# Transformer trunk with gated feed-forwards, attention mixers and seven-product matrix multiplication

A Trainium2 kernel in Tile, and a series of changes to it. Each change is traced through the code, then its result is given.

The activations `x` stay in SBUF as eight [128, 512] slices of one tile, and `ffn` adds gated feed-forward results to them while the two mixers handle attention. Matrix products use pairs of rounded and residual operands, and most feed-forward blocks are formed from seven half-size products that accumulate in PSUM banks "A", "B" and "D". A `Stream` holds the slots in program order; a slot of `Seven` issues its matmuls and queues its evacuations with `st.later`, under a step number, and `step` runs all callbacks of one number in list order. `copied`, `c11`, `c22`, `c12` and `c21` read the banks on ScalarE and VectorE and build the `gu` tiles, which share three slots of the tag "e". Dependencies follow the order in which the code issues the accesses, so the list order decides what each callback finds.

## The inputs

The reference program's inputs, by name, type and shape:

~~~text
x: float32 [1, 512, 1024]
ffn_pre_norm: float32 [2, 1024]
ffn_pre_w_gate: float32 [2, 1024, 2816]
ffn_pre_w_up: float32 [2, 1024, 2816]
ffn_pre_w_down: float32 [2, 2816, 1024]
mix_norm: float32 [2, 1024]
ffn_post_norm: float32 [2, 1024]
ffn_post_w_gate: float32 [2, 1024, 2816]
ffn_post_w_up: float32 [2, 1024, 2816]
ffn_post_w_down: float32 [2, 2816, 1024]
even_w_in: float32 [1, 1024, 2560]
even_w_out: float32 [1, 1024, 1024]
gmlp_ln_g: float32 [1, 8, 64]
gmlp_ln_b: float32 [1, 8, 64]
gmlp_w_s: float32 [1, 8, 128, 128]
gmlp_b_s: float32 [1, 8, 128]
odd_w_in: float32 [1, 1024, 3072]
odd_w_out: float32 [1, 1024, 1024]
diff_lambda_q1: float32 [1, 64]
diff_lambda_k1: float32 [1, 64]
diff_lambda_q2: float32 [1, 64]
diff_lambda_k2: float32 [1, 64]
diff_subln_g: float32 [1, 128]
final_norm: float32 [1024]
~~~

## The kernel

This version passes the check below. Parts that the changes do not touch are left out, as marked.

~~~python
import math
from contextlib import ExitStack
import numpy as np
import concourse.bass as bass
import concourse.tile as tile
from concourse import mybir
from concourse.masks import make_identity
from concourse._compat import with_exitstack
F32 = mybir.dt.float32
F32R = mybir.dt.float32r
I32 = mybir.dt.int32
AF = mybir.ActivationFunctionType
OP = mybir.AluOpType
AX = mybir.AxisListType
P = 128
T = 512
D = 1024
KT = D // P
TT = T // P
FF = 2816
NF = FF // P
HF = NF // 2
EPS = 1e-6
BIG = 3.0e38
LAMBDA_INIT = 0.8 - 0.6 * math.exp(-0.3 * 1)
@with_exitstack
def trunk_kernel(ctx: ExitStack, tc: tile.TileContext, a, out):
    nc = tc.nc
    const = ctx.enter_context(tc.tile_pool(name="const", bufs=1))
    act = ctx.enter_context(tc.tile_pool(name="act", bufs=1))
    sm = ctx.enter_context(tc.tile_pool(name="sm", bufs=2))
    ps = ctx.enter_context(tc.tile_pool(name="ps", bufs=8, space=bass.MemoryType.PSUM))
    def bank(name):
        return ps.tile([P, 512], F32, name=name, tag="bank")
    BUFS = {"r2": 28, "h": 19, "tmp": 7, "row": 4}
    def t2k(tag, name, dt=F32):
        return act.tile([P, T], dt, name=name, tag=tag, bufs=BUFS[tag])
    def tmp(name, dt=F32):
        return t2k("tmp", name, dt)
    def w4(name, dt=F32):
        return act.tile([P, 2, T], dt, name=name, tag="w4", bufs=14)
    EB = 3
    EV = (2, 4, 5)
    EV0 = (5, 9, 10)
    OD = (3, 4, 6, 7, 9, 10)
    class Item:
        def __init__(self, loads, raw, pre=None, frees=1, free_pre=0, ahead=0, post=None):
            self.loads, self.raw, self.pre, self.frees, self.free_pre = loads, raw, pre, frees, free_pre
            self.ahead, self.post = ahead, post
    class Stream:
        def __init__(self):
            self.slots, self.items, self.pend = [], [], {}
            self.tokens, self.need, self.loaded, self.live = [], [], 0, 0
            self.pres, self.halves, self.cur, self.mids = 0, [], 0, []
            self.raws = 2
            self.rounded, self.moved = [], []
            self.behind = None
        def item(self, it):
            self.items.append(it)
            if not it.loads:
                self.need.append(len(self.tokens))
                return
            at = len(self.tokens) - it.ahead
            self.tokens[at:at] = it.loads
            self.need = [n + len(it.loads) if n > at else n for n in self.need]
            self.need.append(max(self.need[-1:] + [at + len(it.loads)]))
        def add(self, items, fn, dense=False, raws=2, ahead=3):
            first = len(self.items)
            for it in items:
                self.item(it)
            self.slots.append((first, len(self.items), fn, dense, raws, ahead))
        def later(self, n, fn, front=False):
            fns = self.pend.setdefault(self.cur + n, [])
            fns.insert(0 if front else len(fns), fn)
        def load(self, must, may):
            must = self.need[min(must, len(self.items)) - 1] if must else 0
            may = self.need[min(may, len(self.items)) - 1]
            while self.loaded < must or (self.loaded < may and self.live < self.raws):
                self.moved.append(self.tokens[self.loaded]())
                self.loaded += 1
                self.live += 1
        def pre_to(self, n):
            while self.pres < min(n, len(self.items)):
                it = self.items[self.pres]
                self.load(self.pres + 1, self.pres + 1)
                self.pres += 1
                if it.pre:
                    it.pre()
                self.live -= it.free_pre
# ... lines 90 to 126 left out
        def step(self):
            self.cur += 1
            mids, self.mids = self.mids, []
            for aux in self.pend.pop(self.cur, []) + mids:
                aux()
        def drain(self):
            while self.pend or self.mids:
                self.step()
    st = Stream()
    def chunk(*srcs, mixed=None):
        keep = {}
        def load():
            t = w4("w_raw").rearrange("p n t -> p (n t)")
            o = 0
            if mixed:
                v = t.rearrange("p (e q c) -> p e q c", q=2, c=mixed)
                for q, s in enumerate(srcs):
                    done = nc.sync.dma_start(v[:, :, q], s.rearrange("p (e c) -> p e c", c=mixed))
                keep["raw"] = t
                return done
            for s in srcs:
                done = nc.sync.dma_start(t[:, o:o + s.shape[1]], s)
                o += s.shape[1]
            keep["raw"] = t[:, :o]
            return done
        return Item([load], lambda: keep["raw"])
    def mm3(o, sh, sl, mh, ml, first, last):
        nc.tensor.matmul(o, sh, mh, start=first, stop=False)
        nc.tensor.matmul(o, sh, ml, start=False, stop=False)
        nc.tensor.matmul(o, sl, mh, start=False, stop=last)
    gains = const.tile([P, 7, KT], F32, name="gains")
    nc.scalar.dma_start(gains, a["gains"])
    xs = act.tile([P, KT, T], F32, name="x")
# ... lines 160 to 162 left out
    nc.sync.dma_start(x[0], a["xT"][0])
    for q, s in enumerate(cuts):
        for c in range(2):
            (nc.sync if q + c else nc.scalar).dma_start(first_raws[c][:, s], a["gu0"][0, c][:, s])
# ... lines 167 to 173 left out
    for n in range(2):
        nc.tensor.matmul(pw, warm[:, :P], warm, start=True, stop=True)
    neg_gains = const.tile([P, 7, KT], F32, name="neg_gains")
    nc.vector.tensor_scalar(neg_gains, gains, -1.0, None, op0=OP.mult)
    ident = const.tile([P, P], F32, name="ident")
    make_identity(nc, ident)
    eps1 = const.tile([P, 1], F32, name="eps1")
    nc.vector.memset(eps1, EPS)
    ones1 = const.tile([P, 1], F32, name="ones1")
    nc.vector.memset(ones1, 1.0)
    def rsqrt(dst, src, scale, n, plus=EPS):
        v, y, a, b = [sm.tile([P, n], F32, name=f"rs{i}") if n <= 32 else tmp(f"rs{i}") for i in range(4)]
# ... lines 186 to 196 left out
    class Norm:
        def __init__(self, idx):
            self.idx = idx
            self.hi, self.lo = {}, {}
            self.acc = self.row = None
        def gain(self, k):
            return gains[:, self.idx, k:k + 1]
        def split(self, k):
            g = self.gain(k)
            hi, lo = t2k("r2", "xh", F32R), t2k("r2", "xl", F32R)
            nc.scalar.activation(hi, x[k], AF.Copy, scale=g)
            self.rest_of = nc.vector.scalar_tensor_tensor(lo, x[k], g, hi.bitcast(F32), op0=OP.mult, op1=OP.subtract)
            self.hi[k], self.lo[k] = hi, lo
        def square(self, k):
# ... lines 211 to 214 left out
            nc.scalar.activation(sq, x[k], AF.Square)
            if not new:
                nc.vector.tensor_add(self.acc, self.acc, sq)
        def feed(self, k):
            self.split(k)
            self.square(k)
        def sums(self):
            pc = bank("pc")
            for t in range(TT):
                nc.tensor.matmul(pc[:, t:t + 1], self.acc[:, t * P:(t + 1) * P], ones1, start=True, stop=True)
            self.col = sm.tile([P, TT], F32, name="rcol", bufs=2)
            self.root = rsqrt(self.col, pc[:, :TT], 1.0 / D, TT)
        def spread(self):
            self.row = bcast_row(self.col, "R")
        def finish_soon(self, wait=1, gap=1):
            self.ready = st.cur + wait + gap
            st.later(wait, self.sums)
            st.later(wait + gap, self.spread)
    LO, HI = slice(0, 256), slice(256, 512)
    KLO, KHI = (0, 1, 2, 3), (4, 5, 6, 7)
    ORDER = (0, 4, 1, 5, 2, 6, 3, 7)
    class SevenNorm(Norm):
        def __init__(self, idx):
            super().__init__(idx)
            self.xt, self.rest = {}, {}
        def halves(self, t, src):
            nc.scalar.activation(t[:, 0], src, AF.Copy)
            nc.vector.tensor_sub(t[:, 1], src, t[:, 0].bitcast(F32))
        def whole(self, p):
            k, q = KLO[p], KHI[p]
            for c, i, s in ((1, k, LO), (2, q, LO), (3, q, HI)):
                self.xt[c, p] = (self.hi[i][:, s], self.lo[i][:, s])
        def sums_for(self, p):
            k, q = KLO[p], KHI[p]
            n, nq = neg_gains[:, self.idx, k:k + 1], neg_gains[:, self.idx, q:q + 1]
            ta, tb = tmp("x17"), tmp("x26")
            x1, x7, b22, x6 = ta[:, LO], ta[:, HI], tb[:, LO], tb[:, HI]
            if p % 2 == 0:
                self.x4 = tmp("x4")
            x4 = self.x4[:, (LO, HI)[p % 2]]
            new = {c: t2k("r2", f"xt{c}", F32R).rearrange("p (n t) -> p n t", n=2) for c in (5, 6, 7)}
            nc.scalar.activation(b22, x[q][:, HI], AF.Copy, scale=self.gain(q))
            nc.vector.tensor_sub(x1, x[k][:, HI], x[k][:, LO])
            nc.vector.scalar_tensor_tensor(x7, x[k][:, HI], n, b22, op0=OP.mult, op1=OP.add)
            nc.vector.scalar_tensor_tensor(x6, x[k][:, LO], n, x7, op0=OP.mult, op1=OP.subtract)
            nc.scalar.activation(new[5][:, 0], x1, AF.Copy, scale=n)
            self.halves(new[6], x6)
            nc.vector.scalar_tensor_tensor(new[5][:, 1], x1, n, new[5][:, 0].bitcast(F32),
                                           op0=OP.mult, op1=OP.subtract)
            self.halves(new[7], x7)
            nc.vector.scalar_tensor_tensor(x4, x[q][:, LO], nq, x6, op0=OP.mult, op1=OP.subtract)
            for c, t in new.items():
                self.xt[c, p] = (t[:, 0], t[:, 1])
            self.rest[p] = x4
        def last_sums(self):
            for p in range(4):
                k = KLO[p]
                t = (self.hi[k][:, HI], self.lo[k][:, HI])
                nc.scalar.activation(t[0], self.rest[p], AF.Copy)
                nc.vector.tensor_sub(t[1], self.rest[p], t[0].bitcast(F32))
                self.xt[4, p] = t
    def bcast_row(col, name, keep_psum=False):
        pr = bank("pr")
        for t in range(TT):
            nc.tensor.transpose(pr[:, t * P:(t + 1) * P], col[:, t:t + 1].to_broadcast([P, P]), ident)
        if keep_psum:
            return pr
        row = t2k("row", name)
        nc.scalar.activation(row, pr, AF.Copy)
        return row
    def split(src, name, tag):
        return split_into(t2k(tag, name + "h", F32R), t2k(tag, name + "l", F32R), src)
    def split_into(hi, lo, src):
        nc.scalar.activation(hi, src, AF.Copy)
        nc.vector.tensor_sub(lo, src, hi.bitcast(F32))
        return hi, lo
    def project(b, w, norm, ks=range(KT)):
        for k in ks:
            s = slice(k * P, (k + 1) * P)
            mm3(b, w[0][:, s], w[1][:, s], norm.hi[k], norm.lo[k], k == 0, k == KT - 1)
    BANK = {1: "A", 6: "A", 7: "A", 4: "A", 2: "B", 5: "D", 3: "D"}
    class Seven:
        def __init__(self, n, order):
            self.n, self.order = n, order
            self.raw, self.bank, self.allocs = {}, {}, []
        def load(self, name, *quarters):
            def go():
                t = self.raw[name] = w4("w_raw").rearrange("p n t -> p (n t)")[:, :2 * self.n * P]
                for i, q in enumerate(quarters):
                    dst, src = self.source(t, *q)
                    if i == 0:
                        nc.sync.dma_start(dst, src)
                    else:
                        nc.gpsimd.dma_start(dst, src, accum_op=OP.add)
            return go
        def item(self, c):
            r = self.raw
            def raw(n):
                return lambda: r[n]
            def add(dst, other):
                return lambda: nc.vector.tensor_add(r[dst], r[dst], r[other])
            if c == 1:
                return Item([self.load("a11", (0, 0))], raw("a11"), frees=0)
            if c == 2:
                known = self.order > 1
                return Item([] if known else [self.load("a12", (0, 1))], raw("a12"), frees=int(known or self.order == 0))
            if c == 3:
                if self.order == 0:
                    return Item([], raw("z"))
                known = self.order == 1
                return Item([] if known else [self.load("a12", (0, 1))], raw("z"), add("z", "a12"), free_pre=int(known))
            if c == 4:
                return Item([self.load("a22", (1, 1))], raw("a22"))
            if c == 5:
                return Item([self.load("z", (1, 0), (1, 1))], raw("z"), frees=0, ahead=1)
            if c == 6:
                def post():
                    dst, s = self.source(r["z"], 0, 1)
                    nc.gpsimd.dma_start(dst, s, accum_op=OP.add)
                return Item([], raw("z"), add("z", "a11"), frees=0, free_pre=1, post=post if self.order == 0 else None)
            return Item([self.load("c", (0, 0), (1, 0))], raw("c"), ahead=1)
        def slot(self, c):
            name, new = BANK[c], c in (1, 2, 5)
            def fn(w):
                if new:
                    self.bank[name] = bank("p" + name)
                b = self.bank[name]
                go = {"skip_group_check": True}
                for p in range(self.n):
                    t = self.moving(c, p)
                    for j in range(2):
                        o = b[:, j * 256:(j + 1) * 256]
                        s = slice((j * self.n + p) * P, (j * self.n + p + 1) * P)
                        nc.tensor.matmul(o, w[0][:, s], t[0], start=new and p + j == 0, stop=False, **go)
                        nc.tensor.matmul(o, w[0][:, s], t[1], start=False, stop=False, **go)
                        nc.tensor.matmul(o, w[1][:, s], t[0], start=False, stop=p == self.n - 1, **go)
                for i, (n, aux) in enumerate(self.after(c)):
                    st.later(n, aux, i == 0 and aux not in self.allocs)
            return fn
        def add(self, c, raws=7):
            st.add([self.item(c)], self.slot(c), dense=True, raws=raws)
    def pair(ap):
        return ap.rearrange("p (g t) -> p g t", g=2)
    PARTS = ((0, 3), (3, 6), (6, 9), (9, HF))
    def ffn(which, norm, feed):
        gu, wd = a[f"gu{which}"], a[f"wd{which}"]
        plain = 1 if which else 2
        H, G = {}, {}
        spare = {}
        def gu_tile():
            return act.tile([P, 2, T], F32, name="gu", tag="e", bufs=3)
        def h_tile(c=None):
            if c not in (2, 4):
                return t2k("h", "h", F32R)
            if c == 2:
                spare["t"] = w4("h", F32R)
            return spare["t"][:, (2, 4).index(c)]
        def seven(s):
            return s < PARTS[-1][0]
        def product_of(f, s=slice(0, T)):
            g = G[f]
            nc.vector.tensor_mul(g[:, 1, s], g[:, 1, s], g[:, 0, s])
        def last(s):
            return any(s == e - 1 for _, e in PARTS)
        def parts(hi, lo, src):
            nc.scalar.activation(hi, src, AF.Copy)
            nc.vector.tensor_sub(lo, src, hi.bitcast(F32))
        def operand(s, c, src):
            t = h_tile(c if last(s) else None).rearrange("p (n t) -> p n t", n=2)
            parts(t[:, 0], t[:, 1], src)
            H[c, s] = (t[:, 0], t[:, 1])
        def operands(s, cs, src):
            hi, lo = h_tile(), h_tile()
            parts(hi, lo, src)
            for c, t in zip(cs, (LO, HI)):
                H[c, s] = (hi[:, t], lo[:, t])
        def whole_split(f):
            H[f] = split(G[f][:, 1], "h", "h")
        def quarter(s, m, half):
            return G[s + m * HF][:, 1, half]
        sums = {}
        def sums_57(s):
            t = tmp("h57")
            nc.vector.tensor_sub(t[:, LO], quarter(s, 0, LO), quarter(s, 0, HI))
            nc.vector.tensor_sub(t[:, HI], quarter(s, 1, HI), quarter(s, 0, HI))
            operands(s, (5, 7), t)
            sums[s] = t
        def sum_6(s):
            t = tmp("h64")
            nc.vector.scalar_tensor_tensor(t[:, LO], quarter(s, 0, LO), -1.0, sums[s][:, HI],
                                           op0=OP.mult, op1=OP.subtract)
            sums[s] = t
        def sum_4(s):
            t = sums[s]
            nc.vector.scalar_tensor_tensor(t[:, HI], quarter(s, 1, LO), -1.0, t[:, LO],
                                           op0=OP.mult, op1=OP.subtract)
        def first_operands(s):
            operand(s, 1, quarter(s, 0, LO))
            sums_57(s)
        def other_operands(s):
            operands(s, (2, 3), G[s + HF][:, 1])
            sum_6(s)
            sum_4(s)
            operands(s, (6, 4), sums[s])
        def behind_tap(s):
            if which and s == plain:
                with tc.issue_after(steps[s + 1].tap.ins):
                    other_operands(s)
            else:
                other_operands(s)
        class Up(Seven):
            def __init__(self, s):
                super().__init__(4, int(last(s)))
                self.s, self.seven = s, seven(s)
                self.late = last(s) and seven(s)
                self.v = {}
                self.allocs = [self.c11, self.c22]
            def source(self, t, m, half):
                return (t.rearrange("p (g c) -> p g c", g=2),
                        gu[self.s + m * HF].rearrange("g p c -> p g c")[:, :, half * T:(half + 1) * T])
            def moving(self, c, p):
                return norm.xt[c, p]
            def after(self, c):
                s = self.s
                if c in (1, 6):
                    return [(1, lambda: self.copied(c))]
                if c == 2:
                    return [(1, self.c11)]
                if c == 7:
                    return [(1, lambda: self.copied(c)), (1, self.c22)]
                if c == 3:
                    if self.late:
                        return [(1, self.c12), (2, lambda: sums_57(s)), (3, self.sixth)]
                    if last(s):
                        return [(1, self.c12), (2, lambda: product_of(s)), (2, lambda: whole_split(s))]
                    return [(1, self.c12), (2, lambda: product_of(s))] + (
                        [(2, lambda: first_operands(s)), (3, lambda: behind_tap(s))] if self.seven
                        else [(3, lambda: whole_split(s))])
                if c == 4:
                    if self.late:
                        return [(1, self.c21), (2, lambda: product_of(s + HF, LO)), (3, self.second),
                                (4, lambda: operand(s, 4, sums[s][:, HI]))]
                    if last(s):
                        return [(1, self.c21), (1, lambda: product_of(s + HF)), (1, lambda: whole_split(s + HF))]
                    return [(1, self.c21), (2, lambda: product_of(s + HF))] + (
                        [] if self.seven else [(3, lambda: whole_split(s + HF))])
                return []
            def copied(self, c):
                v = tmp("v")
                self.tap = nc.scalar.activation(v, self.bank["A"], AF.Copy, scale=-1.0 if c == 7 else 1.0)
                self.v[c] = pair(v)
            def row(self, s):
                return norm.row[:, None, s].to_broadcast([P, 2, s.stop - s.start])
            def c11(self):
                g = G[self.s] = gu_tile()
                nc.vector.tensor_add(g[:, :, LO], self.v[1], pair(self.bank["B"]))
                if self.late:
                    nc.vector.tensor_mul(g[:, :, LO], g[:, :, LO], self.row(LO))
                    self.quarter_done(0, LO)
                    st.later(1, lambda: operand(self.s, 1, quarter(self.s, 0, LO)))
            def quarter_done(self, m, s):
                g = G[self.s + m * HF]
                nc.scalar.activation(g[:, 0, s], g[:, 0, s], AF.Silu)
                product_of(self.s + m * HF, s)
            def c22(self):
                t = G[self.s + HF] = gu_tile()
                g = t[:, :, HI]
                nc.vector.tensor_sub(g, self.v[7], pair(self.bank["D"]))
                nc.vector.tensor_mul(g, g, self.row(HI))
                if self.late:
                    self.quarter_done(1, HI)
                    st.later(1, lambda: operand(self.s, 3, quarter(self.s, 1, HI)))
            def c12(self):
                g = G[self.s]
                nc.vector.tensor_add(g[:, :, HI], self.v[6], pair(self.bank["D"]))
                if self.late:
                    nc.vector.tensor_mul(g[:, :, HI], g[:, :, HI], self.row(HI))
                    self.quarter_done(0, HI)
                else:
                    nc.vector.tensor_mul(g, g, norm.row[:, None].to_broadcast([P, 2, T]))
                    nc.scalar.activation(g[:, 0], g[:, 0], AF.Silu)
            def c21(self):
                g = G[self.s + HF]
                nc.vector.scalar_tensor_tensor(g[:, :, LO], pair(self.bank["A"]), -1.0,
                                               self.row(LO), op0=OP.mult, op1=OP.mult)
                s = LO if self.late else slice(0, T)
                nc.scalar.activation(g[:, 0, s], g[:, 0, s], AF.Silu)
            def sixth(self):
                sum_6(self.s)
                operand(self.s, 6, sums[self.s][:, LO])
            def second(self):
                operand(self.s, 2, quarter(self.s, 1, LO))
                sum_4(self.s)
        class Down(Seven):
            def __init__(self, d, s0, s1):
                super().__init__(s1 - s0, 2)
                self.d, self.s0, self.cols = d, s0, slice(s0 * P, s1 * P)
            def source(self, t, m, half):
                d = self.d + 2 * m
                return (t.rearrange("p (d c) -> p d c", d=2),
                        wd[half, d:d + 2].rearrange("d p c -> p d c")[:, :, self.cols])
            def moving(self, c, p):
                return H[c, self.s0 + p]
            def after(self, c):
                m, half, sign = {1: (0, LO, 1), 2: (0, LO, 1), 5: (1, HI, -1), 6: (0, HI, 1),
                                 7: (1, HI, -1), 3: (0, HI, 1), 4: (1, LO, -1)}[c]
                def go():
                    o = xs[:, self.d + 2 * m:self.d + 2 * m + 2, half]
                    nc.vector.scalar_tensor_tensor(o, pair(self.bank[BANK[c]]), 0.5 * sign, o,
                                                   op0=OP.mult, op1=OP.add)
                return [(1, go)]
        def down(ds, s0, s1):
            n = s1 - s0
            late = (s1 - 1, s1 - 1 + HF)
            def fn(*ws):
                py = {}
                order = [s for s in range(s0, s1)] + [s + HF for s in range(s0, s1)]
                runs = [order] if len(ds) == 1 else [[f for f in order if f not in late], list(late)]
                for r, fs in enumerate(runs):
                    for d, w in zip(ds, ws):
                        if r == 0:
                            py[d] = bank("py")
                        for f in fs:
                            i = (f - s0) if f < HF else n + f - HF - s0
                            s = slice(i * P, (i + 1) * P)
                            mm3(py[d], w[0][:, s], w[1][:, s], *H[f], r == 0 and f == fs[0],
                                r == len(runs) - 1 and f == fs[-1])
                        if r == len(runs) - 1:
                            nc.vector.scalar_tensor_tensor(x[d], py[d], 0.5, x[d], op0=OP.mult, op1=OP.add)
                            feed(d)
                            if which == 2 and d == ORDER[-1]:
                                st.behind = norms[4].rest_of
            return fn
        def down_halves(ds, s0, s1, root):
            n = s1 - s0
            order = [s for s in range(s0, s1)] + [s + HF for s in range(s0, s1)]
            def fn(*ws):
                root(G[s1 - 1 + HF][:1, 0, :1])
                py = {d: bank("py") for d in ds}
                go = {"skip_group_check": True}
                for t in (LO, HI):
                    for j, d in enumerate(ds):
                        w = ws[j // 2]
                        for f in order:
                            i = (f - s0) if f < HF else n + f - HF - s0
                            i += j % 2 * 2 * n
                            s = slice(i * P, (i + 1) * P)
                            hi, lo = H[f]
                            nc.tensor.matmul(py[d][:, t], w[0][:, s], hi[:, t],
                                             start=t == LO and f == order[0], stop=False, **go)
                            nc.tensor.matmul(py[d][:, t], w[0][:, s], lo[:, t], start=False, stop=False, **go)
                            nc.tensor.matmul(py[d][:, t], w[1][:, s], hi[:, t], start=False,
                                             stop=f == order[-1], **go)
                        nc.vector.scalar_tensor_tensor(x[d][:, t], py[d][:, t], 0.5, x[d][:, t],
                                                       op0=OP.mult, op1=OP.add)
                        feed(d, t)
            return fn
        def product(f, pg, pu):
            t = G[f] = gu_tile()
            g, u = t[:, 0], t[:, 1]
            nc.vector.tensor_mul(g, pg, norm.row)
            nc.scalar.activation(g, g, AF.Silu)
            nc.vector.tensor_mul(u, pu, norm.row)
            nc.vector.tensor_mul(u, u, g)
            if f >= HF:
                st.later(1, lambda: first_operands(f - HF))
                st.later(2, lambda: other_operands(f - HF))
        banks = {}
        def x_sums(p):
            if which > 0:
                return norm.sums_for(p)
            with tc.issue_after((st.rounded[p // 2 + 1] if p < 3 else norm.root).ins):
                norm.sums_for(p)
        def squares(n):
            with tc.issue_after(st.rounded[n].ins):
                for k in range(4 * n, 4 * n + 4):
                    norm.square(k)
        def first(wg, wu):
            if which == 0:
                squares(0)
                st.later(1, lambda: squares(1))
                norm.finish_soon(4, 1)
            else:
                norm.finish_soon()
            wait = norm.ready - st.cur
            pg, pu = bank("pg"), bank("pu")
            if which == 0:
                both = ((pg, wg), (pu, wu))
                s = slice(0, P)
                for b, w in both:
                    begun = nc.tensor.matmul(b, w[0][:, s], norm.hi[0], start=True, stop=False)
                with tc.issue_after(begun.ins):
                    for i, m in ((0, norm.lo), (1, norm.hi)):
                        for b, w in both:
                            nc.tensor.matmul(b, w[i][:, s], m[0], start=False, stop=False)
            for ks in [[k] for k in range(1, KT)] if which == 0 else (ORDER[:-1], ORDER[-1:]):
                for b, w in ((pg, wg), (pu, wu)):
                    project(b, w, norm, ks)
            for p in range(4):
                norm.whole(p)
            st.later(wait, lambda: product(0, pg, pu))
            for p in range(4):
                st.later(p + (2 if which == 0 and p == 3 else 1), lambda p=p: x_sums(p))
        def gate(f):
            def fn(w):
                banks[f] = bank("pg")
                project(banks[f], w, norm)
            return fn
        def up(f):
            def fn(w):
                b = bank("pu")
                project(b, w, norm)
                st.later(max(1, norm.ready - st.cur), lambda: product(f, banks[f], b))
                if f == HF + plain - 1:
                    st.later(4 if which else 2, norm.last_sums)
            return fn
        def add(items, fn, raws=7, dense=1, ahead=3):
            st.add(items, fn, dense=dense, raws=raws, ahead=ahead)
        early = 2 if which == 0 else 1
        add([chunk(gu[0, 0]), chunk(gu[0, 1])], first, 5)
        for f in range(plain):
            for f in (f, f + HF):
                if f > 0:
                    add([chunk(gu[f, 0])], gate(f), dense=early)
                    add([chunk(gu[f, 1])], up(f), dense=early)
        steps = [Up(s) for s in range(HF)]
        steps[plain].add(1)
        if which:
            steps[plain].add(2)
        for s0, s1 in PARTS:
            for s in range(max(s0, plain), s1):
                for c in (5, 6, 2, 7, 1, 3, 4) if last(s) else (5, 6, 2, 7, 1, 4, 3):
                    if c == 1:
                        if s + 1 < HF and (s == plain or s > s0):
                            steps[s + 1].add(1)
                    elif c == 2 and which and s == plain:
                        continue
                    elif s == plain or s > s0 or c in (3, 4):
                        steps[s].add(c, 5 if s == HF - 1 else 7)
            if s1 < HF:
# ... lines 655 to 659 left out
            cols = slice(s0 * P, s1 * P)
            if which < 3:
                for ds in [ORDER[:2]] + [(d,) for d in ORDER[2:]]:
                    add([chunk(wd[0, d][:, cols], wd[1, d][:, cols]) for d in ds], down(ds, s0, s1), 5,
                        ahead=2 if which == 2 and ds == ORDER[-1:] else 3)
                continue
            add([chunk(wd[0, d][:, cols], wd[1, d][:, cols]) for d in ORDER[:2]], down(ORDER[:2], s0, s1), 5)
            add([chunk(*[wd[m, d][:, cols] for d in ORDER[i:i + 2] for m in range(2)]) for i in (2, 4, 6)],
                down_halves(ORDER[2:], s0, s1, lambda g: nc.scalar.activation(warm1[:1], g, AF.Sqrt, scale=0.0, bias=eps1[:1])), 5)
    def out_proj(w, halves, hi, lo, norm):
        py = {}
        def mul(d, ws, ks):
            for k in ks:
                s = slice(((d % 2) * 4 + k % 4) * P, ((d % 2) * 4 + k % 4 + 1) * P)
                mm3(py[d], ws[0][:, s], ws[1][:, s], hi[k], lo[k],
                    k == halves[0][0], k == halves[1][-1])
        def done(d):
            nc.vector.tensor_add(x[d], py[d], x[d])
            norm.split(d)
            if d < 4:
                st.later(2, lambda: norm.square(d))
            else:
                norm.square(d)
        def begin(p):
            def fn(ws):
                for d in (2 * p, 2 * p + 1):
                    py[d] = bank("py")
                    mul(d, ws, halves[0])
            return fn
        def end(p):
            def fn(ws):
                for d in (2 * p, 2 * p + 1):
                    mul(d, ws, halves[1])
                    done(d)
            return fn
        def end_early(wa, wb):
# ... lines 696 to 703 left out
            for d in range(4):
                mul(d, (wa, wb)[d // 2], [k for k in halves[1] if k not in done_ks[d]])
                done(d)
        st.add([chunk(w[0, 0])], begin(0))
# ... lines 708 to 713 left out
    mask = const.tile([P, 512], F32, name="mask")
# ... lines 715 to 717 left out
    SWAP = list(range(8, 16)) + list(range(8)) + list(range(16, 32))
    def rope_tables(norm):
        both = []
        for n in range(2):
            t = t2k("row", "rope")
            nc.sync.dma_start(t, a["rope"][:, n])
            nc.gpsimd.tensor_mul(t, t, norm.row)
            both.append(t)
        return both
    HALF = (slice(0, 64), slice(64, P))
    def two(name, dt=F32):
        return w4(name, dt)
    def rotated(pq, tables, place, at_once=False):
        cr, sr = tables
        sw, q = tmp("sw"), tmp("q")
# ... lines 733 to 740 left out
    class Pair:
        def __init__(self):
            self.QS, self.KH, self.KL = [], [], []
        def q(self, q):
            for h in range(2):
                own, other = HALF[h], HALF[1 - h]
                t = t2k("r2", "qs", F32R)
                nc.scalar.activation(t[own], q[own], AF.Copy)
                nc.vector.tensor_sub(t[other], q[own], t[own].bitcast(F32))
                self.QS.append(t)
# ... lines 751 to 755 left out
            def move():
                with tc.issue_after(st.moved[-1].ins):
                    nc.sync.dma_start(u[a].bitcast(F32), t[b].bitcast(F32))
                    nc.sync.dma_start(u[b].bitcast(F32), t[b].bitcast(F32))
                nc.gpsimd.dma_start(t[b].bitcast(F32), t[a].bitcast(F32))
# ... lines 761 to 764 left out
        def scores(self, c, su, o, ebufs):
            nm = sm.tile([P, TT], F32, name="nm")
# ... lines 767 to 780 left out
            all_e = act.tile([P, 10 * P], F32, name="e", tag="e", bufs=ebufs)
# ... lines 782 to 789 left out
            return es
    def transposed(probs, whole=False):
        out_, pts = [], []
        for j in range(TT):
# ... lines 794 to 819 left out
    def attend_tokens(v, pt):
        o = bank("o")
        for j in range(TT):
            for i in range(j, TT):
                s = slice(i * P, (i + 1) * P)
                nc.tensor.matmul(o[:, s], pt[j][:, (i - j) * P:(i - j + 1) * P], v[j], start=i == 0,
                                 stop=i == j, skip_group_check=True)
        return o
    def project_tokens(w, norm, begin, evac):
# ... lines 829 to 844 left out
        for c in range(4):
            st.add([chunk(w[c])], part(c))
    def qk_slots(w, norm, tables, pair, hold, after, soon=False):
        def fn(o):
            def go(ws):
                b = bank("pq")
                project(b, ws, norm)
                def evac():
                    rotated(b, tables(), pair.k if o == 0 else pair.q, o == 0 and soon)
                    if o == 1 and hold:
                        st.later(1, after)
                    elif o == 1:
                        after()
                if hold:
                    st.later(hold - o, evac)
                else:
                    evac()
# ... lines 862 to 864 left out
    def even_mixer(norm, then):
# ... lines 866 to 869 left out
        s2 = sm.tile([P, TT, 8], F32, name="ln_s2", bufs=1)
        rs = sm.tile([P, TT, 8], F32, name="ln_rs", bufs=1)
        def begin():
# ... lines 873 to 883 left out
            ln = sm.tile([P, 2, 4], F32, name="ln", bufs=1)
# ... lines 885 to 887 left out
            bs = act.tile([P, T], F32, name="bs", tag="e", bufs=EB)
# ... lines 889 to 902 left out
        def by_group(g):
            return g.rearrange("p (g d) -> p g d", d=64)
# ... lines 905 to 915 left out
        def center(t):
            g = cen[t]
            mean = sm.tile([P, 8], F32, name="ln_m")
# ... lines 919 to 925 left out
        def finish_gate(t):
            g = cen[t]
            nc.vector.tensor_tensor(by_group(g), by_group(g),
                                    rs[:, t, :, None].to_broadcast([P, 8, 64]), op=OP.mult)
            split_gate(t)
        def split_gate(t):
            gh[t], gl[t] = split(cen[t], "g", "h")
# ... lines 933 to 967 left out
        def begin_values():
            for m in range(4):
                st.later(1 + m, lambda m=m: mix_group(m))
# ... lines 971 to 985 left out
        def attend_half(h, pt):
            o = bank("o")
            for j in range(TT):
                v = box["v"][j][h // 4][:, h % 4].rearrange("p n d -> p (n d)")
                for i, part in enumerate(pt[j] if j < TT - 1 else pt[j][:1]):
                    nc.tensor.matmul(o[:, j * P:], v, part, start=j + i == 0, stop=j == TT - 1)
            return o
        def head(p, pair, h):
            keep = {}
            def s():
                keep["su"] = sm.tile([P, TT], F32, name="su")
# ... lines 997 to 1004 left out
            def t():
                keep["pt"] = transposed(keep["e"])
# ... lines 1007 to 1018 left out
        def pair_slots(p):
            pair = Pair()
            qk_slots(a["eqk"][p], norm, lambda: box["rope"], pair, 0,
                     lambda: [head(p, pair, h) for h in range(2)], p > 0)
# ... lines 1023 to 1030 left out
    def odd_mixer(norm, then):
        mh, ml = {}, {}
        box = {}
        def begin():
# ... lines 1035 to 1040 left out
            ld = sm.tile([P, 2], F32, name="ld", bufs=1)
            nc.vector.tensor_reduce(ld, lp, axis=AX.X, op=OP.add)
            nc.scalar.activation(ld, ld, AF.Exp)
            neg_lam = sm.tile([P, 1], F32, name="neg_lam", bufs=1)
            nc.vector.tensor_sub(neg_lam, ld[:, 1:2], ld[:, 0:1])
            nc.vector.tensor_scalar(neg_lam, neg_lam, -LAMBDA_INIT, None, op0=OP.add)
            sg = sm.tile([P, 1], F32, name="sg", bufs=1)
# ... lines 1048 to 1050 left out
            box["eps"] = sm.tile([P, TT, 8], F32, name="ln_s2", bufs=1)
        def head(h, pair):
            keep = {}
            def s0():
                keep["su"] = sm.tile([P, 2 * TT], F32, name="su2")
                keep["e0"] = pair.scores(0, keep["su"], 0, EB)
            def s1():
                su = keep["su"]
                e0, e1 = keep["e0"], pair.scores(1, su, TT, EB)
                ratio = sm.tile([P, TT], F32, name="su")
# ... lines 1061 to 1066 left out
            def t():
                keep["pt"] = transposed(keep["e0"], True)
            def o():
                o_ = attend_tokens([v[:, (h % 4) * P:(h % 4 + 1) * P] for v in box["v", h // 4]], keep["pt"])
                keep["o"] = t2k("r2", "o")
                nc.scalar.activation(keep["o"], o_, AF.Copy)
                sq = tmp("sq")
                nc.scalar.activation(sq, o_, AF.Square)
                keep["sq"] = sq
            def c():
                ss = sm.tile([P, TT], F32, name="oss")
                nc.vector.tensor_reduce(ss, keep["sq"].rearrange("p (t d) -> p t d", d=P), axis=AX.X, op=OP.add)
                col = sm.tile([P, TT], F32, name="ocol")
                rsqrt(col, ss, 1.0 / P, TT, box["eps"][:, :, h])
                o_ = keep["o"].rearrange("p (t d) -> p t d", d=P)
                nc.vector.tensor_tensor(o_, o_, col[:, :, None].to_broadcast([P, TT, P]), op=OP.mult)
# ... lines 1083 to 1112 left out
            def evac():
                box["v", q] = [t2k("h", "v") for _ in range(TT)]
                for t, v in enumerate(box["v", q]):
                    nc.scalar.activation(v, b[t], AF.Copy, scale=norm.col[:, t:t + 1])
# ... lines 1117 to 1142 left out
    twice = const.tile([P, KT], F32, name="twice")
    nc.vector.tensor_scalar(twice, gains[:, last.idx], 2.0, None, op0=OP.mult)
    def scaled(k, s):
        nc.scalar.activation(x[k][:, s], x[k][:, s], AF.Copy, scale=twice[:, k:k + 1])
    def last_feed(k, s=slice(0, T)):
# ... lines 1148 to 1171 left out
        r, v, y, both = [sm.tile([P, n // P], F32, name=f"rs{i}") for i in range(4)]
# ... lines 1173 to 1217 left out
def _stationary(w):
    n = w.shape[1] // P
    return w.reshape(KT, P, n, P).transpose(2, 1, 0, 3).reshape(n, P, KT * P)
def _two(w0, w1):
    return np.stack([_stationary(w0), _stationary(w1)], 1)
def _moving(w):
    return w.reshape(4, 2, P, 512).transpose(0, 2, 1, 3).reshape(4, P, 1024)
def _pairs(w):
    return w.reshape(2, 4, P, 4, 256).transpose(3, 0, 2, 1, 4).reshape(4, 2, P, 1024)
def _out(w, order):
    v = w.reshape(2, 4, P, 4, 2, P).transpose(3, 0, 2, 4, 1, 5).reshape(4, 2, P, 1024)
    return v[:, order]
def _down(w):
    return w.reshape(2, HF, P, KT, P).transpose(0, 3, 2, 1, 4).reshape(2, KT, P, HF * P)
# ... lines 1232 to 1241 left out
def kernel(**inputs):
# ... lines 1243 to 1271 left out
    for name, v in a.items():
        v = np.ascontiguousarray(v)
        arrays[f"in_{name}"] = v
        aps[name] = nc.dram_tensor(f"in_{name}", v.shape, mybir.dt.from_np(v.dtype), kind="ExternalInput").ap()
    out = nc.dram_tensor("out", (KT, P, T), F32, kind="ExternalOutput").ap()
# ... lines 1277 to 1282 left out
~~~

## The check

Each version is built for the chip and then run in the instruction-level simulator with its race detector on. The run must end, and the outputs must be finite and agree with the reference within bounds. A version can fail by a data race (a PSUM bank conflict among them), a semaphore race, a deadlock, NaN or inf, wrong values, a read of memory that it has not written, or a refusal by the build. The simulator fills memory that was never written with NaN and refuses most reads of bytes that still belong to an earlier tile. Tile gives a tile its slot at its first write; tiles of one tag take their slots in the order in which the code first writes them, while other ready work may be reordered; a deadlock over slots is found when the kernel is built.

## Change 1, to the kernel above

~~~diff
--- before.py
+++ after.py
@@ -296,7 +296,7 @@
     class Seven:
         def __init__(self, n, order):
             self.n, self.order = n, order
-            self.raw, self.bank, self.allocs = {}, {}, []
+            self.raw, self.bank = {}, {}
         def load(self, name, *quarters):
             def go():
                 t = self.raw[name] = w4("w_raw").rearrange("p n t -> p (n t)")[:, :2 * self.n * P]
@@ -348,8 +348,8 @@
                         nc.tensor.matmul(o, w[0][:, s], t[0], start=new and p + j == 0, stop=False, **go)
                         nc.tensor.matmul(o, w[0][:, s], t[1], start=False, stop=False, **go)
                         nc.tensor.matmul(o, w[1][:, s], t[0], start=False, stop=p == self.n - 1, **go)
-                for i, (n, aux) in enumerate(self.after(c)):
-                    st.later(n, aux, i == 0 and aux not in self.allocs)
+                for n, aux in self.after(c):
+                    st.later(n, aux, c == 6)
             return fn
         def add(self, c, raws=7):
             st.add([self.item(c)], self.slot(c), dense=True, raws=raws)
@@ -428,7 +428,6 @@
                 self.s, self.seven = s, seven(s)
                 self.late = last(s) and seven(s)
                 self.v = {}
-                self.allocs = [self.c11, self.c22]
             def source(self, t, m, half):
                 return (t.rearrange("p (g c) -> p g c", g=2),
                         gu[self.s + m * HF].rearrange("g p c -> p g c")[:, :, half * T:(half + 1) * T])
@@ -477,6 +476,7 @@
                 nc.scalar.activation(g[:, 0, s], g[:, 0, s], AF.Silu)
                 product_of(self.s + m * HF, s)
             def c22(self):
+                self.copied(7)
                 t = G[self.s + HF] = gu_tile()
                 g = t[:, :, HI]
                 nc.vector.tensor_sub(g, self.v[7], pair(self.bank["D"]))
~~~

The change removes `allocs`, has `slot` pass `c == 6` to `st.later` as the front flag, and makes `c22` call `self.copied(7)` in addition to the call that `after(7)` schedules. Two things are to be checked: whether every `copied` reads bank "A" before the next product is added to it, and whether the additional `v` tile gets a "tmp" slot without waiting on work ordered behind it.

Products 1, 6, 7 and 4 of an `Up` share bank "A"; only product 1 takes a new bank, so the others add to it. `slot` queues each `copied` that `after` returns with delay 1 under the key `self.cur + n`. The front flag sets only the position inside that key's list, and `step` calls the list in one loop that holds no slot's matmuls. Appending `copied(1)`, `c12` or `c21` therefore moves none of them past a product. The new call in `c22` stands in the same list as the scheduled `copied(7)`, so both read the same sum. At s = 10 `c21`, `product_of` and `whole_split` keep their listed order.

The tag "tmp" has seven slots. The first `v` has one access, its own `nc.scalar.activation`, because `self.v[7]` is rebound before any read; its slot comes free when that write ends. Of the tiles written before it, `v[6]` alone has a printed reader still to be issued, in `c12`; the readers of `h57`, `h64` and `x4` are issued earlier, and the next step's `v[1]` is written later. With seven slots, the second `v` waits on nothing issued after it.

Verdict: it passes the check.

Result: the version passed the check.

## Change 2, on top of change 1

~~~diff
--- before.py
+++ after.py
@@ -349,7 +349,7 @@
                         nc.tensor.matmul(o, w[0][:, s], t[1], start=False, stop=False, **go)
                         nc.tensor.matmul(o, w[1][:, s], t[0], start=False, stop=p == self.n - 1, **go)
                 for n, aux in self.after(c):
-                    st.later(n, aux, c == 6)
+                    st.later(n, aux, n == 1)
             return fn
         def add(self, c, raws=7):
             st.add([self.item(c)], self.slot(c), dense=True, raws=raws)
~~~

The change makes `slot` pass `n == 1` instead of `c == 6` as the front flag of `st.later`, so every callback of delay 1 that `slot` queues is inserted at the head of its list. Two things are to be checked: whether the `gu_tile` allocations of `c11` and `c22` keep an order the "e" slots can serve, and whether `c21`, `product_of` and `whole_split` from `after(4)` run in that order.

`gu_tile` uses the tag "e" with `bufs=3`. `c11` takes `G[s]` and is queued by product 2; `c22` takes `G[s + HF]` and is queued by product 7, which both order tuples place after 2. Each now heads its own list, so the two tiles keep that order. In `after(7)` the second insertion puts `c22` ahead of the scheduled copy, but `c22` calls `self.copied(7)` itself, so `self.v[7]` is set.

In `after(4)`, step s = `HF - 1` = 10 ends the part `(9, HF)`, so `last(s)` holds, while `seven(s)` needs s < 9. It returns `c21`, `product_of` and `whole_split`, all with delay 1. Three insertions at index 0 leave `whole_split`, `product_of`, `c21`.

`c22` has written only `t[:, :, HI]` of `G[21]`; `c21` makes the first write of the `LO` columns. `whole_split(21)` runs before it and reads all 512 columns of `G[21][:, 1]`. Half of them still belong to an earlier `gu` tile of the reused slot. On a chip, the split would take stale and unfinished values.

Verdict: it reads memory that it has not written, or goes out of bounds.

Result: the version read memory that it had not written, or went out of bounds.

~~~text
RuntimeError: Attempt to read data for sbuf tensor gu_3881 (id: 522) accessed memory that's potentially conflicting with
  - gu_3387 (line 365, id: 467)
~~~

## Change 3, on top of change 1

~~~diff
--- before.py
+++ after.py
@@ -296,7 +296,7 @@
     class Seven:
         def __init__(self, n, order):
             self.n, self.order = n, order
-            self.raw, self.bank = {}, {}
+            self.raw, self.bank, self.allocs = {}, {}, []
         def load(self, name, *quarters):
             def go():
                 t = self.raw[name] = w4("w_raw").rearrange("p n t -> p (n t)")[:, :2 * self.n * P]
@@ -428,6 +428,7 @@
                 self.s, self.seven = s, seven(s)
                 self.late = last(s) and seven(s)
                 self.v = {}
+                self.allocs = [self.c11, self.c22]
             def source(self, t, m, half):
                 return (t.rearrange("p (g c) -> p g c", g=2),
                         gu[self.s + m * HF].rearrange("g p c -> p g c")[:, :, half * T:(half + 1) * T])
@@ -476,7 +477,6 @@
                 nc.scalar.activation(g[:, 0, s], g[:, 0, s], AF.Silu)
                 product_of(self.s + m * HF, s)
             def c22(self):
-                self.copied(7)
                 t = G[self.s + HF] = gu_tile()
                 g = t[:, :, HI]
                 nc.vector.tensor_sub(g, self.v[7], pair(self.bank["D"]))
~~~

The change restores the `allocs` lists, leaves the front flag at `c == 6`, and removes the `self.copied(7)` call from `c22`, so that only `after(7)` schedules that copy. Two things are to be checked: whether `self.v[7]` is written by the scheduled `copied` before `c22` subtracts from it, and whether that copy reads bank "A" before the product for `c == 4` is added.

`after(7)` returns `lambda: self.copied(c)` first and `self.c22` second, both with delay 1. For c = 7 the flag `c == 6` is false, so `fns.insert(0 if front else len(fns), fn)` appends both to the list of `self.cur + 1`. A head insertion by some product 6 cannot fall between them. `step` calls them in list order: `copied` writes a "tmp" tile and sets `self.v[7]`, then `c22` issues `nc.vector.tensor_sub(g, self.v[7], pair(self.bank["D"]))`. The read is issued after the write, and the dependency follows. The restored `allocs` lists are read by no printed line.

In the version it starts from, the scheduled copy has the same key, and the removed second copy stood in that very list. `step` runs the list without any slot's matmuls inside it, so no copy moves past a product. In the order tuples, 1 or 3 stands between 7 and 4, and at s = 10 product 3 still does. Product 4's matmuls are issued behind the activation and must wait for its read of bank "A".

Verdict: it passes the check.

Result: the version passed the check.

## Change 4, on top of change 1

~~~diff
--- before.py
+++ after.py
@@ -440,7 +440,7 @@
                 if c == 2:
                     return [(1, self.c11)]
                 if c == 7:
-                    return [(1, lambda: self.copied(c)), (1, self.c22)]
+                    return [(1, self.c22)]
                 if c == 3:
                     if self.late:
                         return [(1, self.c12), (2, lambda: sums_57(s)), (3, self.sixth)]
~~~

The change drops the `copied` callback from the list that `after(7)` returns, leaving the call inside `c22` as the only copy of bank "A" after product 7. Two things are to be checked: whether `c22` sets `self.v[7]` before its `tensor_sub` reads it, and whether `c22` runs early enough that bank "A" is copied before product 4 accumulates into it.

`c22` begins with `self.copied(7)`. That call takes a "tmp" tile, copies `self.bank["A"]` into it with scale -1.0, because c is 7, and stores `pair(v)` in `self.v[7]`. Only then does `c22` take its `gu_tile` and issue `nc.vector.tensor_sub(g, self.v[7], pair(self.bank["D"]))`. Write and read are issued inside one call, so no other callback can come between them. `c22` is the only printed reader of `self.v[7]`. Each step now takes one `v` for products 1, 6 and 7, three against seven "tmp" slots.

`after(7)` still queues `c22` with delay 1, and for c = 7 the flag `c == 6` is false, so it is appended under `self.cur + 1`. The dropped lambda had the same key. `step` calls that list in one loop that issues no product, so the copy stays on the same side of every slot. The order tuples place 4 behind 7 with 1 or 3 between. Product 4 is therefore issued after the activation, and its first write to bank "A" waits for that read.

Verdict: it passes the check.

Result: the version passed the check.

## Change 5, on top of change 4

~~~diff
--- before.py
+++ after.py
@@ -349,7 +349,7 @@
                         nc.tensor.matmul(o, w[0][:, s], t[1], start=False, stop=False, **go)
                         nc.tensor.matmul(o, w[1][:, s], t[0], start=False, stop=p == self.n - 1, **go)
                 for n, aux in self.after(c):
-                    st.later(n, aux, c == 6)
+                    st.later(n, aux, n == 1)
             return fn
         def add(self, c, raws=7):
             st.add([self.item(c)], self.slot(c), dense=True, raws=raws)
~~~

The change replaces the front flag `c == 6` in `slot` with `n == 1`, so every delay-1 callback that `slot` queues goes to the head of its list, while `c22` remains the only caller of `copied(7)`. Two things are to be checked: whether callbacks that one `after` call returns with equal delay run in the order their data needs, and whether `c11` and `c22` take "e" slots in a servable order.

`later` places a front callback with `fns.insert(0 if front else len(fns), fn)`, so several front callbacks under one key run in reverse. `after(7)` now holds one entry, and `after(3)` has only `c12` at delay 1. `after(4)` differs at s = `HF - 1` = 10: `last(s)` is true, `seven(s)` is false because 10 is not below 9, and the list is `c21`, `product_of`, `whole_split`, each with delay 1. They run as `whole_split`, `product_of`, `c21`.

By then `c22` has filled `t[:, :, HI]` of `G[21]`, and the `LO` columns wait for `c21`. `whole_split(21)` hands `G[21][:, 1]` to `split`, whose `nc.scalar.activation` reads all 512 columns. Columns 0 to 255 still belong to an earlier `gu` tile, since the tiles of "e" reuse three slots. `product_of` ahead of the Silu is a second fault, but it runs after this read.

`c11` is queued by product 2 and `c22` by product 7, so `G[s]` is still taken before `G[s + HF]`; the slots' order holds. The read of unwritten columns decides, and on a chip it would give wrong operands.

Verdict: it reads memory that it has not written, or goes out of bounds.

Result: the version read memory that it had not written, or went out of bounds.

~~~text
RuntimeError: Attempt to read data for sbuf tensor gu_3865 (id: 514) accessed memory that's potentially conflicting with
  - gu_3373 (line 365, id: 460)
~~~
